# A change to a kernel

A Trainium2 kernel in raw Bass. Each change is traced through the code before it is run; then its result is given, and at the end why.

## The inputs

From the reference program:

~~~python
D_MODEL = 1024
BATCH = 1
SEQ = 512
DEPTH = 2
ATT_WIDTH = D_MODEL // 2
ATT_HEADS = 8
HEAD_DIM = ATT_WIDTH // ATT_HEADS
Q_BLOCK = 128
GMLP_WIDTH = D_MODEL // 4
GMLP_GROUPS = 4
GMLP_GROUP_DIM = GMLP_WIDTH // GMLP_GROUPS
CHUNK = 128
CONV_WIDTH = D_MODEL // 4
CONV_GROUPS = 4
CONV_K = 3
MIX_WIDTH = ATT_WIDTH + GMLP_WIDTH + CONV_WIDTH
SPLIT_SIZES = (ATT_WIDTH, ATT_WIDTH, ATT_WIDTH, ATT_HEADS,
               GMLP_WIDTH, GMLP_WIDTH,
               CONV_WIDTH, CONV_WIDTH, CONV_WIDTH)
IN_COLS = sum(SPLIT_SIZES)
PEER_HEADS = 8
N_KEYS = 128
N_EXPERTS = N_KEYS * N_KEYS
PEER_TOPK = 16
D_KEY = 256
D_HALF = D_KEY // 2
PEER_CHUNK = 128
EPS = 1e-6
kernel_name = "hybrid_fox_gmlp_conv_peer"
_drawn_inputs = setup_inputs
def setup_inputs(seed: int = 0) -> dict:
    key = jax.random.key(seed)
    ks = jax.random.split(key, 16)
    f32 = jnp.float32
    nrm = lambda k, shp: jax.random.normal(k, shp, dtype=f32)
    return {
        "x": nrm(ks[0], (BATCH, SEQ, D_MODEL)),
        "norm1_g": 1.0 + 0.05 * nrm(ks[1], (DEPTH, D_MODEL)),
        "w_in": nrm(ks[2], (DEPTH, D_MODEL, IN_COLS)) * D_MODEL ** -0.5,
        "b_forget": 3.0 + 0.5 * nrm(ks[3], (DEPTH, ATT_HEADS)),
        "sgu_norm_g": 1.0 + 0.05 * nrm(ks[4], (DEPTH, GMLP_WIDTH)),
        "w_spatial": nrm(ks[5], (DEPTH, GMLP_GROUPS, CHUNK, CHUNK)) * CHUNK ** -0.5,
        "b_spatial": 1.0 + 0.1 * nrm(ks[6], (DEPTH, GMLP_GROUPS, CHUNK)),
        "conv_w": nrm(ks[7], (DEPTH, CONV_K, CONV_WIDTH)) * CONV_K ** -0.5,
        "mix_norm_g": 1.0 + 0.05 * nrm(ks[8], (DEPTH, MIX_WIDTH)),
        "w_out": nrm(ks[9], (DEPTH, MIX_WIDTH, D_MODEL)) * MIX_WIDTH ** -0.5,
        "norm2_g": 1.0 + 0.05 * nrm(ks[10], (DEPTH, D_MODEL)),
        "w_query": nrm(ks[11], (DEPTH, D_MODEL, PEER_HEADS * D_KEY)) * D_MODEL ** -0.5,
        "sub_keys": nrm(ks[12], (DEPTH, 2, N_KEYS, D_HALF)) * D_HALF ** -0.5,
        "expert_u": nrm(ks[13], (DEPTH, N_EXPERTS, D_MODEL)) * D_MODEL ** -0.5,
        "expert_v": nrm(ks[14], (DEPTH, N_EXPERTS, D_MODEL)) * PEER_HEADS ** -0.5,
        "final_g": 1.0 + 0.05 * nrm(ks[15], (D_MODEL,)),
    }
def setup_inputs(seed=0):
    import zlib
    import numpy as np
    out = dict(_drawn_inputs(seed))
    spreads = {}
    factors = {}
    for name, (base, spread) in spreads.items():
        noise = np.random.default_rng([zlib.crc32(name.encode()), seed]).standard_normal(out[name].shape)
        drawn = base * np.exp(spread * noise) if base else spread * noise
        out[name] = __import__('jax').numpy.asarray(drawn.astype(out[name].dtype))
    for name, factor in factors.items():
        out[name] = (out[name] * factor).astype(out[name].dtype)
    return out
~~~

## The kernel

This version passes the check below. Parts that the changes do not touch are left out, as marked.

~~~python
from contextlib import ExitStack
from itertools import accumulate, chain
import concourse.bass as bass
from concourse import mybir
ALU = mybir.AluOpType
ACT = mybir.ActivationFunctionType
AX = mybir.AxisListType
F32 = mybir.dt.float32
BF16 = mybir.dt.bfloat16
U32 = mybir.dt.uint32
P = 128
HALF = P // 2
# ... lines 13 to 15 left out
COLS = 256
FOUR = 4
PAIR = 512
NBUF = 9
UNITBUF = 3
RING = 4
SIDE = 2
GROUP = 1
WARM_START, WARM_NORM = 12, 3
# ... lines 25 to 30 stand in the diff
GATE_STEPS = 6
SECOND_HEAD, SECOND_CHUNK = (0, 2), (10, 3)
REST = 20
LEAST = 400
UNIT_LOAD = 1500
P_STEP, PV_STEP, OUT_STEP, AT_STEP, ATT_TAIL = 2, 4, 5, 6, 7
def trunk_kernel(nc, x_d, norm1_g, w_in, b_forget, sgu_g, w_spatial, b_spatial, conv_w, mix_g, w_out,
                 norm2_g, w_query, sub_keys, uv, final_g, out_d):
    L = norm1_g.shape[0]
    T, D = x_d.shape
    TILES = T // P
    DC = D // P
    H = b_forget.shape[1]
    AW = D // 2
    DH = AW // H
    GW = sgu_g.shape[1]
# ... lines 47 to 49 left out
    CC = CW // P
# ... lines 51 to 53 left out
    NE = uv.shape[0] // L
    PH = w_query.shape[3] // 2 // P
    UNITS = 2 * PH
    K = 16
    SLOTS = PH * K
    HC = 2
    CHUNKS = PH // HC
    CS = HC * K
# ... lines 62 to 66 left out
    runs = [[0], [1], list(range(2, TILES))], [list(range(a, a + 2)) for a in range(0, TILES, 2)]
    passes = [(l, tiles) for l in range(L) for tiles in runs[min(l, 1)]]
    NP = len(passes)
    MT = max(len(tiles) for _, tiles in passes)
    first_seq = [sum(len(tiles) for _, tiles in passes[:p]) for p in range(NP + 1)]
    tile_of = [t for _, tiles in passes for t in tiles]
    pass_of = [p for p, (_, tiles) in enumerate(passes) for t in tiles]
    def opens_layer(p):
        return p == 0 or passes[p - 1][0] != passes[p][0]
    inputs = [list(tiles) for _, tiles in passes]
    for p in range(1, NP - 1):
        if len(inputs[p]) == 1 and passes[p - 1][0] == passes[p][0] == passes[p + 1][0]:
            inputs[p], inputs[p + 1] = inputs[p] + inputs[p + 1], []
    in_seq = [sum(map(len, inputs[:p])) for p in range(NP + 1)]
    MI = max(map(len, inputs))
    def wide(p):
        return len(inputs[p]) > len(passes[p][1])
# ... lines 84 to 114 left out
        same = [m for m in range(n) if homes[m] == homes[n]]
# ... lines 116 to 144 left out
    OUT_PARTS = {"OC": (2, AC + GC, DC), "OG": (1, AC, AC + GC), "OA": (0, 0, AC)}
# ... lines 146 to 173 left out
    place, at = {}, 0
# ... lines 175 to 198 left out
    def step_weights(p):
        nt, ni, tiles = len(passes[p][1]), len(inputs[p]), passes[p][1]
# ... lines 201 to 210 left out
        for name, f in out_order:
            n = out_steps(nt, name)
            _, lo, hi = OUT_PARTS[name]
# ... lines 214 to 224 left out
    def first_slot(p):
        return first_seq[p] * SLOTS
    NSLOTS = first_slot(NP)
# ... lines 228 to 251 left out
    def sums_by_tensor(n):
        return sum(not on_vector(m) for m in range(n))
# ... lines 254 to 256 left out
        seq = r // CHUNKS
        if r <= 1:
            return SECOND_HEAD if r == 0 else SECOND_CHUNK
        if seq in first_seq and r % CHUNKS == 0:
# ... lines 261 to 273 left out
    def chunk_no(seq, c):
        return CHUNKS * seq + c
    ctx = ExitStack()
    with ctx:
        def sb(name, shape, dt=F32):
            return ctx.enter_context(nc.sbuf_tensor(name, shape, dt))
        def sem(name):
            return ctx.enter_context(nc.semaphore(name))
        banks = [ctx.enter_context(nc.psum_tensor(f"bank{n}", [P, 512], F32)) for n in range(RING)]
        heads = [ctx.enter_context(nc.psum_tensor(f"heads{n}", [P, 512], F32)) for n in range(2)]
        acc = [ctx.enter_context(nc.psum_tensor(f"acc{n}", [P, 512], F32)) for n in range(2)]
        x = sb("x", [P, TILES, D])
        arena = sb("arena", [P, NBUF, 2 * D])
        diag = sb("diag", [P, NBUF, HALF])
        wring = [sb(f"unit{n}", [P, DC * COLS]) for n in range(UNITBUF)]
        wf = sb("wf", [P, DC, H])
        h_rows = sb("h", [P, 3 * D + DC * MT * P])
        mixC = sb("mixC", [P, CC, MT * P])
        gain = sb("gain", [P, D])
        scores = sb("scores", [P, 2, UNITS, KEYS])
        kT = sb("kT", [P, AC, T])
        v_nat = sb("v_nat", [P, TILES, AW])
        qT = sb("qT", [P, AC, MT * P])
        ug = sb("ug", [P, MT, 2 * GW])
# ... lines 298 to 302 left out
        onehot = sb("onehot", [P, CS * K])
        small = sb("small", [P, 320])
        ident = sb("ident", [P, P])
        identc = sb("identc", [P, HALF])
# ... lines 307 to 319 left out
        iota = sb("iota", [P, K])
        gate = sb("gate", [P, 2, SLOTS])
        eidx = sb("eidx", [P, 2, SLOTS], U32)
        dots = sb("dots", [P, BODY])
        gelu = sb("gelu", [P, BODY])
# ... lines 325 to 330 stand in the diff
                n *= s
            v = region[:, at:at + n]
            if len(shape) == 2:
                v = v.rearrange("p (a b) -> p a b", a=shape[0])
            return v, at + n
        h_nat = [h_rows[:, a * D:(a + 1) * D] for a in (0, 2, 1)]
        hT = h_rows[:, 3 * D:].rearrange("p (c n) -> p c n", c=DC)
        hT3 = h_rows[:, 2 * D:].rearrange("p (c n) -> p c n", c=DC)
        rflat = region[:]
        zpad, y_cv, c_c, vn, zf, h_in, q_in, g_in, mix = {}, {}, {}, {}, {}, {}, {}, {}, {}
        for p in range(NP):
            n, nt, at = len(inputs[p]), len(passes[p][1]), 0
# ... lines 343 to 349 left out
            else:
                vn[p], at = cut(rflat, 2 * FOUR * MT * P, [nt, GW])
                assert at <= 2576, at
            h_in[p] = [hT[:, :, i * P:(i + 1) * P] for i in range(min(n, MT))]
            q_in[p] = [qT[:, :, i * P:(i + 1) * P] for i in range(nt)]
            g_in[p] = [ug[:, i, :] for i in range(nt)]
            mix[p] = [mixC[:, :, i * P:(i + 1) * P] for i in range(nt)]
            if wide(p):
                q0 = first_seq[p]
                own = scores[:, q0 % 2, :, :].rearrange("p u k -> p (u k)")
                c_c[p], at = cut(own, 0, [CC, n * P])
                mix[p] = [cut(own, at, [CC, P])[0]]
                assert q0 % 3 == 1
                h_in[p] = [hT3[:, :, i * P:(i + 1) * P] for i in range(n)]
                q_in[p] = [ug[:, 1, :].rearrange("p (c n) -> p c n", c=AC)]
# ... lines 365 to 368 left out
        for p in range(NP):
            width = T if p else P * (1 + max(passes[p][1]))
# ... lines 371 to 374 left out
        def gates(p):
            if len(g_in[p]) == 1:
                return g_in[p][0].unsqueeze(1)
            return (ug[:] if inputs[p] else h_nat[first_seq[p] % 3].rearrange("p (i n) -> p i n", i=MT))
        qy, _ = cut(rflat, 0, [FOUR, 2 * MT * P])
        junk, _ = cut(rflat, 0, [D])
        o_att = ug
        fin, _ = cut(h_rows[:, 3 * D:], 0, [MT, D])
        sflat = small[:]
        at = 0
        vals, at = cut(sflat, at, [2 * HC, K])
        kidx, at = cut(sflat, at, [2 * HC, K])
        top, at = cut(sflat, at, [HC, K])
        tidx, at = cut(sflat, at, [HC, K])
        tsel, at = cut(sflat, at, [CS])
        tself, at = cut(sflat, at, [CS])
        epart, at = cut(sflat, at, [2, CS])
        assert at <= 320
        kidx, tidx, tsel = kidx.bitcast(U32), tidx.bitcast(U32), tsel.bitcast(U32)
        cand, _ = cut(onehot[:], 0, [K * K])
        ss, r1 = stat[:, 84:84 + MI], stat[:, 88:88 + MI]
        ssc = stat[:, 92:92 + MT]
        ss2, r2 = stat[:, 4:6], stat[:, 96:96 + L * TILES]
        ssm, rm = stat[:, 8:14], stat[:, 14:20]
        gs, gr = stat[:, 20:28], stat[:, 28:36]
        nmax = stat[:, 36:38]
        rsum, rinv = stat[:, 40:56], stat[:, 56:72]
        dn = stat[:, 72:74]
        ssf, rf = stat[:, 76:80], stat[:, 80:84]
        s_xin = [sem(f"x_tile{t}_loaded") for t in range(TILES)]
# ... lines 405 to 411 left out
        s_early = [sem(f"unit_in_slot{n}_loaded") for n in range(NBUF)]
# ... lines 413 to 422 left out
        s_rms = sem("inverse_rms_ready")
# ... lines 424 to 441 left out
        s_land = [sem(f"slot_landed{n}") for n in range(NBUF)]
        s_dot = sem("dot_ready")
        s_ge = sem("expert_gelu_ready")
        s_wt = sem("expert_weight_ready")
        s_dg = sem("diag_ready")
        s_used = sem("slots_summed_by_tensor")
        s_vsum = sem("slots_summed_by_vector")
# ... lines 449 to 454 stand in the diff
            return (banks + acc)[k]
        def wait_free(eng, p, *key):
            k, n = turn(p, *key)
            if n:
                eng.wait_ge(free[k], n)
            return (banks + acc)[k]
# ... lines 461 to 467 left out
        def wait_summed(eng, n):
            if on_vector(n):
                eng.wait_ge(s_vsum, sums_by_vector(n + 1))
            else:
                eng.wait_ge(s_used, sums_by_tensor(n + 1))
        def unit_no(p, *key):
            return units.index((p, *key))
        def unit_rows(n):
            where, k = homes[n]
            return wring[k][:] if where == "ring" else arena[:, k, :]
# ... lines 478 to 480 left out
        def wait_unit_used(eng, p, name, f, half):
# ... lines 482 to 489 left out
            elif half is None:
                key = conv_turns(name, len(inputs[p]))[-1]
            else:
                key = together(name, f, len(passes[p][1] if name == "QY" else inputs[p]))[-1]
            wait_full(eng, p, *key)
        def wait_unit(eng, p, *key):
# ... lines 496 to 499 left out
            if key[2] is None:
                return unit_rows(n).rearrange("p (c n) -> p c n", c=DC)
            return unit_rows(n).rearrange("p (c n) -> p c n", c=DC // 2)
        squares_before = [in_seq[p] + 3 * first_seq[p] for p in range(NP + 1)]
        roots_before = [3 * p + sum(len(tiles) > 0 for tiles in inputs[:p]) for p in range(NP + 1)]
        def idle(n):
            for _ in range(n):
# ... lines 507 to 513 left out
        def advance(work, n, count):
            for _ in range(n):
                if next(work, None) is None:
                    return
                count[0] += 1
        block = ctx.enter_context(nc.Block())
        @block.sync
        def _(sp):
            def load_unit(p, name, f, half):
                l, n = passes[p][0], unit_no(p, name, f, half)
                if unit_before(n):
                    wait_unit_used(sp, *unit_before(n))
# ... lines 526 to 531 left out
                width = D if name == "O" else COLS if half is None else PAIR
                rows = slice(0, DC) if half is None else slice(half * DC // 2, (half + 1) * DC // 2)
                if name == "O":
                    rows, f = slice(2 * f, 2 * f + 2), 0
                elif name == "QY" and p:
                    width, rows = FOUR * COLS, slice(2 * half, 2 * half + 2)
                sp.dma_start(unit_rows(n).rearrange("p (c n) -> p c n", n=width),
                             w[l, :, rows, o + f * COLS:o + f * COLS + width]).then_inc(unit_loaded(n), 16)
            def load_forget(p):
                if p:
                    wait_full(sp, made_by(p - 1), "ZF")
                sp.dma_start(wf[:], w_in[passes[p][0], :, :, O_F:O_F + H]).then_inc(s_wf, 16)
            def load_layer(p):
                l = passes[p][0]
                if p:
                    wait_full(sp, p - 1, "GM")
                    sp.wait_ge(s_scored, NQ * p)
                    sp.wait_ge(s_vn, p)
                sp.dma_start(wsp[:], w_spatial[l]).then_inc(s_layer, 16)
                sp.dma_start(sgu_b[:], sgu_g[l:l + 1, :].broadcast_to([P, GW])).then_inc(s_layer, 16)
                sp.dma_start(keysT[:], sub_keys[l]).then_inc(s_layer, 16)
            def load_gain(p):
                if p:
                    sp.wait_ge(s_h, 2 * first_seq[p])
                l = passes[p][0]
                sp.dma_start(gain[:], norm2_g[l:l + 1, :].broadcast_to([P, D])).then_inc(s_gain, 16)
            def load_x(t):
                sp.dma_start(x[:, t, :], x_d[t * P:(t + 1) * P, :]).then_inc(s_xin[t], 16)
            for t in passes[0][1]:
                load_x(t)
            for p in range(NP):
                if p and inputs[p]:
                    load_forget(p)
                for k, key in enumerate(units_of[p]):
                    load_unit(p, *key)
                    if p == 0 and k == 0:
                        sp.dma_start(g1[:], norm1_g.rearrange("l (c p) -> p l c", p=P),
                                     allow_slow_non_contiguous=True).then_inc(s_g1, 16)
                    if p == 0 and k == 1:
                        load_forget(0)
                        sp.dma_start(bf[:], b_forget.rearrange("l h -> h l"), allow_slow_non_contiguous=True).then_inc(s_const, 16)
                    if p == 0 and k == 4:
                        sp.dma_start(mixg[:], mix_g.rearrange("l p c -> p l c")).then_inc(s_const, 16)
                        sp.dma_start(bsp[:], b_spatial.rearrange("l p g -> p l g")).then_inc(s_const, 16)
                        sp.dma_start(cw[:], conv_w.rearrange("l p a c -> p l a c")).then_inc(s_const, 16)
                    if k == (UNITBUF - 1 if p else 5) and opens_layer(p):
                        load_layer(p)
                    if key == ("K", 0, 1) and opens_layer(p):
                        load_gain(p)
                    if p == 0 and key == ("O", 3, None):
                        for t in range(TILES):
                            if t not in passes[0][1]:
# ... lines 584 to 594 stand in the diff
            nc.gpsimd.memset(causal[:], 0.0).then_inc(s_setup, 1)
            nc.gpsimd.memset(ones[:], 1.0).then_inc(s_setup, 1)
            nc.gpsimd.memset(neghalf[:], -0.5).then_inc(s_setup, 1)
            nc.gpsimd.iota(iota[:], pattern=[[1, K]], base=0, channel_multiplier=0,
                           allow_small_or_imprecise_dtypes=True).then_inc(s_setup, 1)
# ... lines 600 to 606 left out
            for j in range(2):
                own = slice(j * HALF, (j + 1) * HALF)
                pool.wait_ge(s_setup, 8 + j)
                nc.gpsimd.tensor_copy(identc[own, :], ident[own, own]).then_inc(s_setup, 1)
            pool.wait_ge(s_setup, 10)
            roots = [0]
            def inverse_roots(dst):
                roots[0] += 1
                pool.wait_ge(s_ms, roots[0])
                nc.gpsimd.tensor_tensor(dst, dst, neghalf[:, 0:dst.shape[1]], ALU.pow).then_inc(s_rms, 1)
            def mixer_roots():
                inverse_roots(rm)
                yield from idle(3)
            def dense(p):
                l, tiles = passes[p]
                nt, ni = len(tiles), len(inputs[p])
                if ni:
                    yield from idle(3)
                    inverse_roots(r1[:, 0:ni])
                    yield from idle(NORM_STEPS - 3 + GAP + 3 * ni)
                else:
                    yield 1
                    inverse_roots(gr[:, 0:nt * GG])
                    yield from idle(GATE_STEPS - 1 + GAP)
                def input_products(names):
                    for name, f in names:
                        for e in range(unit_steps(ni)):
                            if (name, e) == ("CC", 1):
                                inverse_roots(gr[:, 0:nt * GG])
# ... lines 636 to 640 left out
                first, other = order_in(p)
                yield from input_products(first)
# ... lines 643 to 651 left out
                inverse_roots(r2[:, first_seq[p]:first_seq[p] + nt])
                yield from idle(GAP - 3)
                yield from idle(NQ * unit_steps(nt) + tail_steps(p))
            def final(t):
                yield from idle(3)
                inverse_roots(rf[:, t:t + 1])
                yield from idle(5)
            def last_norms(p):
                for t in range(TILES):
                    if t not in passes[p][1]:
                        yield from final(t)
            work, count = all_steps(dense, last_norms), [0]
            advance(work, steps_ahead(), count)
            for n in range(NSLOTS):
                advance(work, due(n - POOL_LAG) - count[0], count)
                seq, j = n // SLOTS, n % SLOTS
                if j % CS == 0 and n:
                    pool.wait_ge(s_idx, HC * (chunk_no(seq, j // CS) + 1))
                elif n == 0:
                    pool.wait_ge(s_first, 1)
                elif n in (K // 2, K):
                    pool.wait_ge(s_idx, n // K + 1)
                if n >= NBUF:
                    wait_summed(pool, n - NBUF)
# ... lines 676 to 687 stand in the diff
            def step(ins):
                steps[0] += 1
                ins.then_inc(s_act, 1)
                act.wait_ge(s_act, steps[0])
            def bank_view(b, shape):
# ... lines 693 to 701 left out
            def square(src, out, total):
# ... lines 703 to 705 left out
                nc.scalar.activation(out[:, 0:src.shape[1]], src, ACT.Square, accum_out=total).then_inc(s_sq, 1)
            def gate_exp(nth, seq, lo, hi):
                act.wait_ge(s_rms, roots_before[pass_of[seq] + 1])
                act.wait_ge(s_gexp, nth + 1)
                nc.scalar.activation(top[:, lo:hi, :], top[:, lo:hi, :], ACT.Exp, scale=r2[:, seq:seq + 1]).then_inc(s_sc, 1)
            roots = [0]
            def dense(p):
                l, tiles = passes[p]
# ... lines 714 to 716 left out
                for i, t in enumerate(inputs[p]):
                    if l == 0:
                        act.wait_ge(s_xin[t], 16)
                    else:
                        act.wait_ge(s_xe, first_seq[0] + (l - 1) * TILES + t + 1)
                    square(x[:, t, :], junk, ss[:, i:i + 1])
                if ni:
                    yield from idle(6)
                    act.wait_ge(s_rms, roots_before[p] + 1)
# ... lines 726 to 730 left out
                first, other = order_in(p)
                def square_conv():
                    act.wait_ge(s_cv, in_count(p))
                    nc.scalar.activation(c_c[p], y_cv[p], ACT.Square).then_inc(s_cvsq, 1)
                def input_products(names):
                    for name, f in names:
                        for e in range(unit_steps(ni)):
                            if (name, f, e) == (*first[0], 0):
# ... lines 739 to 789 left out
                def attention():
                    for s in range(nt * H + ATT_TAIL):
                        if s < nt * H:
# ... lines 793 to 798 left out
                            ins = nc.scalar.activation(prob[p][:, s % 2, 0:W], b[:, 0:W], ACT.Exp, bias=nmax[:, s % 2:s % 2 + 1],
                                                       accum_out=rsum[:, i * H + h:i * H + h + 1])
# ... lines 801 to 810 left out
                            copy_out(probT[p][:, v % 2, 0:(tiles[v // H] + 1) * P], p, "P", v)
# ... lines 812 to 828 left out
                def take_scores(c):
                    act.wait_ge(s_scored, NQ * p + c + 1)
                    for i in range(nt):
                        seq = q0 + i
                        if c == 0 and seq >= 2:
                            act.wait_ge(s_idx, HC * (chunk_no(seq - 2, CHUNKS - 1) + 1))
# ... lines 835 to 871 left out
            def final(t):
                act.wait_ge(s_xe, (L - 1) * TILES + t + 1)
                square(x[:, t, :], junk, ssf[:, t:t + 1])
                yield from idle(8)
            def last_norms(p):
                for t in range(TILES):
                    if t not in passes[p][1]:
                        yield from final(t)
            act.wait_ge(s_setup, 10)
            nc.scalar.activation(junk16[:, 0:2], ones[:], ACT.Square)
            work, count = all_steps(dense, last_norms), [0]
            advance(work, steps_ahead(), count)
            for n in range(0, NSLOTS, GROUP):
                seq, j, b = n // SLOTS, n % SLOTS, n % BODY
                for g in range(GROUP):
                    advance(work, due(n + g - ACT_LAG) - count[0], count)
                    for r in routes(n + g):
                        if exp_slot(r) == n + g:
                            gate_exp(gates_no(r), r // CHUNKS, 0 if r else 1, HC)
                if n == 0:
                    act.wait_ge(s_gates, 1)
                elif n == K:
# ... lines 894 to 899 stand in the diff
                                     scale=r2[:, seq:seq + 1]).then_inc(s_ge, GROUP)
                act.wait_ge(s_ge, n + GROUP)
                for g in range(GROUP):
                    nc.scalar.activation(wts[:, b + g:b + g + 1], gelu[:, b + g:b + g + 1], ACT.Copy,
                                         scale=gate[:, seq % 2, j + g:j + g + 1]).then_inc(s_wt, 1)
                if on_vector(n):
                    continue
                act.wait_ge(s_wt, n + GROUP)
                if n >= NBUF:
                    wait_summed(act, n - NBUF)
                for g in range(GROUP):
# ... lines 911 to 918 stand in the diff
            steps = [0]
            def step(ins):
                steps[0] += 1
                ins.then_inc(s_vec, 1)
                dve.wait_ge(s_vec, steps[0])
# ... lines 924 to 928 left out
            roots = [0]
            def mean_square(dst, src, width):
                return V.tensor_scalar(dst, src, 1.0 / width, EPS, ALU.mult, ALU.add)
            def ask_roots(ins):
                ins.then_inc(s_ms, 1)
                roots[0] += 1
            def ask_exp(lo, hi):
                step(V.tensor_copy(dn[:, lo:hi], top[:, lo:hi, 0]))
                V.tensor_tensor(top[:, lo:hi, :], top[:, lo:hi, :], dn[:, lo:hi].unsqueeze(2).broadcast_to([P, hi - lo, K]),
                                ALU.subtract).then_inc(s_gexp, 1)
            def take_gates(seq, c, lo, hi, nth):
                dve.wait_ge(s_sc, nth + 1)
                step(V.tensor_reduce(dn[:, lo:hi], top[:, lo:hi, :], AX.X, ALU.add))
                step(V.reciprocal(dn[:, lo:hi], dn[:, lo:hi]))
                V.tensor_tensor(gate[:, seq % 2, c * CS + lo * K:c * CS + hi * K].rearrange("p (h k) -> p h k", h=hi - lo),
                                top[:, lo:hi, :], dn[:, lo:hi].unsqueeze(2).broadcast_to([P, hi - lo, K]),
                                ALU.mult).then_inc(s_gates, 1)
# ... lines 946 to 954 left out
            def first_head(l, seq):
# ... lines 956 to 963 left out
                step(V.tensor_tensor(s.rearrange("p (a b) -> p a b", a=W),
                                     vals[:, 0, 0:W].unsqueeze(2).broadcast_to([P, W, W]),
                                     vals[:, 1, 0:W].unsqueeze(1).broadcast_to([P, W, W]), ALU.add))
# ... lines 967 to 982 left out
            def eight_numbers(l, seq, at, width):
# ... lines 984 to 986 left out
                for half in range(2):
# ... lines 988 to 995 left out
                    step(V.tensor_tensor(oh, oh, epart[:, half, 0:width].unsqueeze(1).broadcast_to([P, W, width]), ALU.mult))
                    step(V.tensor_reduce(epart[:, half, K:K + W], oh, AX.X, ALU.add))
                number = epart[:, 0, K:K + W]
                step(V.scalar_tensor_tensor(out=number, in0=number, scalar=float(KEYS), in1=epart[:, 1, K:K + W],
                                            op0=ALU.mult, op1=ALU.add))
                step(V.tensor_scalar(number, number, float(l * NE), None, ALU.add))
                return V.tensor_copy(eidx[:, seq % 2, at:at + W], number)
            def topk_head(seq, h, k):
# ... lines 1004 to 1014 left out
                step(V.tensor_tensor(s.rearrange("p (a b) -> p a b", a=K),
                                     vals[:, 2 * k, :].unsqueeze(2).broadcast_to([P, K, K]),
                                     vals[:, 2 * k + 1, :].unsqueeze(1).broadcast_to([P, K, K]), ALU.add))
# ... lines 1018 to 1025 left out
            def expert_numbers(l, seq, c, lo, hi):
                n, k = hi - lo, slice(lo * K, hi * K)
# ... lines 1028 to 1030 left out
                for half in range(2):
# ... lines 1032 to 1037 left out
                    ep = epart[:, half, k]
# ... lines 1039 to 1041 left out
                    step(V.tensor_tensor(oh, iota[:].unsqueeze(1).broadcast_to([P, n * K, K]),
                                         self.unsqueeze(2).broadcast_to([P, n * K, K]), ALU.is_equal))
                    yield 1
                    step(V.tensor_tensor(oh4, oh4, ep3.unsqueeze(2).broadcast_to([P, n, K, K]), ALU.mult))
                    yield 1
                    step(V.tensor_reduce(ep, oh, AX.X, ALU.add))
                    yield 1
# ... lines 1049 to 1054 stand in the diff
                l, tiles = passes[p]
                nt, t0, q0 = len(tiles), tiles[0], first_seq[p]
                ni = len(inputs[p])
                N, M = nt * P, ni * P
                done = squares_before[p]
                q = made_by(p)
                def square_v():
                    wait_freed(dve, q, "G", len(inputs[q]) - 1 if not ni else nt - 1)
                    step(V.tensor_tensor(vn[p], gates(p)[:, :, GW:2 * GW], gates(p)[:, :, GW:2 * GW], ALU.mult))
                def ask_gate_roots():
                    step(V.tensor_reduce(gs[:, 0:nt * GG], vn[p].rearrange("p i (g d) -> p (i g) d", g=GG),
                                         AX.X, ALU.add))
                    ask_roots(mean_square(gr[:, 0:nt * GG], gs[:, 0:nt * GG], GD))
                def norm_v():
                    dve.wait_ge(s_rms, roots[0])
                    dve.wait_ge(s_layer, 16 * 3 * (l + 1))
                    step(V.tensor_tensor(vn[p].rearrange("p i (g d) -> p i g d", g=GG),
                                         gates(p)[:, :, GW:2 * GW].rearrange("p i (g d) -> p i g d", g=GG),
                                         gr[:, 0:nt * GG].rearrange("p (i g) -> p i g", i=nt).unsqueeze(3)
                                         .broadcast_to([P, nt, GG, GD]), ALU.mult))
                    V.tensor_tensor(vn[p], vn[p], sgu_b[:].unsqueeze(1).broadcast_to([P, nt, GW]), ALU.mult)\
                     .then_inc(s_vn, 1)
                if ni:
                    yield from idle(3)
                    dve.wait_ge(s_sq, done + ni)
                    ask_roots(mean_square(r1[:, 0:ni], ss[:, 0:ni], D))
# ... lines 1081 to 1090 left out
                for i in range(ni):
                    for f in range(2):
                        b = wait_full(dve, p, "T1", i, f)
                        is_free(V.tensor_tensor(h_in[p][i][:, f * 4:(f + 1) * 4, :],
                                                b[:].rearrange("p (c n) -> p c n", c=4),
                                                g1[:, l, f * 4:(f + 1) * 4].unsqueeze(2).broadcast_to([P, 4, P]),
                                                ALU.mult), p, "T1", i, f)
                        yield 1
                if ni:
# ... lines 1100 to 1104 left out
                    is_free(V.tensor_scalar(z0, b[0:H, 0:M], bf[:, l:l + 1], None, ALU.add), p, "ZF")
                    wait_freed(dve, p, "ZF")
                    V.scalar_tensor_tensor(out=z1, in0=z0, scalar=-1.0, in1=z0, op0=ALU.mult, op1=ALU.min).then_inc(s_zf, 1)
                    yield 1
                last = unit_steps(ni) - 1
                first, other = order_in(p)
                def input_products(names):
                    for name, f in names:
                        for e in range(unit_steps(ni)):
# ... lines 1114 to 1162 left out
                            if (name, e) == ("CB", last):
                                y = y_cv[p]
                                if wide(p):
# ... lines 1166 to 1171 left out
                                    V.tensor_tensor(mix[p][0], y[:, :, 0:P],
                                                    mixg[:, l, AC + GC:DC].unsqueeze(2).broadcast_to([P, CC, P]),
                                                    ALU.mult).then_inc(s_cv, 1)
                                else:
# ... lines 1176 to 1179 left out
                                    V.tensor_tensor(mixC[:, :, 0:M], y, mixg[:, l, AC + GC:DC].unsqueeze(2).broadcast_to([P, CC, M]),
                                                    ALU.mult).then_inc(s_cv, 1)
                            yield 1
                def gates_out():
                    b = wait_full(dve, p, "GM")
                    for g in range(GG):
                        sl = slice(g * GD, (g + 1) * GD)
                        u = gates(p)[:, :, sl]
                        ins = V.scalar_tensor_tensor(out=u, in0=b[:, 0:nt * GW].rearrange("p (i n) -> p i n", i=nt)[:, :, sl],
# ... lines 1189 to 1193 left out
                    if wide(p):
                        b = wait_full(dve, p, "CS")
                        V.tensor_copy(ssm[:, 4:5], b[:, 0:1])
                        is_free(V.tensor_copy(ssc[:, 0:ni - 1], b[:, 1:ni]), p, "CS")
                    elif ni:
                        b = wait_full(dve, p, "CS")
                        is_free(V.tensor_copy(ssm[:, 4:4 + nt], b[:, 0:nt]), p, "CS")
# ... lines 1201 to 1205 left out
                def attention():
                    for s in range(nt * H + ATT_TAIL):
# ... lines 1208 to 1224 left out
                        if s == nt * H + ATT_TAIL - 1:
                            dve.wait_ge(s_sq, done + ni + 2 * nt)
                            wait_freed(dve, q, "CS")
# ... lines 1228 to 1235 left out
                def attention_rows(i):
                    b = wait_full(dve, p, "AT", i)
                    is_free(V.tensor_tensor(hT[:, 0:AC, i * P:(i + 1) * P], b[:].rearrange("p (c n) -> p c n", c=AC),
                                            mixg[:, l, 0:AC].unsqueeze(2).broadcast_to([P, AC, P]), ALU.mult),
                            p, "AT", i)
                yield from input_products(first)
# ... lines 1242 to 1246 left out
                dve.wait_ge(s_rms, roots[0])
                for name, f in out_order:
                    cols, k = slice(f * COLS, (f + 1) * COLS), OUT_PARTS[name][0]
# ... lines 1250 to 1254 left out
                    for i, t in enumerate(tiles):
                        xs = x[:, t, cols]
                        ins = V.scalar_tensor_tensor(out=xs, in0=b[:, i * COLS:(i + 1) * COLS],
                                                     scalar=rm[:, 2 * k + i:2 * k + i + 1], in1=xs,
                                                     op0=ALU.mult, op1=ALU.add)
# ... lines 1260 to 1265 left out
                    if name == "OA" and f % 2:
# ... lines 1267 to 1269 left out
                        cols = slice((f - 1) * COLS, (f + 1) * COLS)
                        for i, t in enumerate(tiles):
                            V.tensor_tensor(h_nat[(q0 + i) % 3][:, cols], x[:, t, cols], gain[:, cols],
                                            ALU.mult).then_inc(s_h, 1)
# ... lines 1274 to 1276 left out
                ask_roots(mean_square(r2[:, q0:q0 + nt], ss2[:, 0:nt], D))
                yield from idle(GAP - 3)
                yield from idle(2 * unit_steps(nt))
                if p == 0:
                    first_head(l, 0)
                    ask_exp(0, 1)
                    take_gates(0, 0, 0, 1, 0)
                yield from idle((NQ - 2) * unit_steps(nt) + tail_steps(p))
            def add_experts(seq, t):
# ... lines 1286 to 1293 stand in the diff
                step(V.tensor_tensor(x[high, t, first], acc[1][high, :], x[high, t, first], ALU.add))
                dve.nop().then_inc(s_xe, 1)
            def add_weighted(n):
                t = tile_of[n // SLOTS]
                dve.wait_ge(s_wt, n + 1)
                if sums_by_vector(n):
                    dve.wait_ge(s_vsum, sums_by_vector(n))
                V.scalar_tensor_tensor(out=x[:, t, :], in0=arena[:, n % NBUF, D:2 * D], scalar=wts[:, n % BODY:n % BODY + 1],
                                       in1=x[:, t, :], op0=ALU.mult, op1=ALU.add).then_inc(s_vsum, 1)
            def final(t):
                yield from idle(3)
                dve.wait_ge(s_sq, squares_before[NP] + t + 1)
                ask_roots(mean_square(rf[:, t:t + 1], ssf[:, t:t + 1], D))
                yield from idle(3)
                dve.wait_ge(s_rms, roots[0])
                dve.wait_ge(s_gain, 16 * (L + 1))
                if t >= MT:
                    dve.wait_ge(s_st[t % MT], 16 * (t // MT))
                V.scalar_tensor_tensor(out=fin[:, t % MT, :], in0=x[:, t, :], scalar=rf[:, t:t + 1],
                                       in1=gain[:], op0=ALU.mult, op1=ALU.mult).then_inc(s_out, 1)
                yield from idle(2)
            def last_norms(p):
                for t in range(TILES):
                    if t not in passes[p][1]:
                        yield from final(t)
            work, count = all_steps(dense, last_norms), [0]
            advance(work, steps_ahead(), count)
            plan = {}
            for n in range(NSLOTS):
                seq, j = n // SLOTS, n % SLOTS
                for r in routes(n):
                    if n == route_at(r)[0]:
                        plan[r] = routing(passes[0][0] + r // CHUNKS // TILES, r // CHUNKS, r % CHUNKS)
                    for _ in range(route_at(r)[1]):
                        next(plan[r], None)
                advance(work, due(n - DVE_LAG) - count[0], count)
                dve.wait_ge(s_land[n % NBUF], 16 * (n // NBUF + 1))
                uu = arena[:, n % NBUF, 0:D]
                V.tensor_tensor_reduce(out=uu, in0=uu, in1=h_nat[seq % 3], scale=1.0, scalar=0.0,
                                       op0=ALU.mult, op1=ALU.add,
                                       accum_out=dots[:, n % BODY:n % BODY + 1]).then_inc(s_dot, 1)
                if n >= VEC_LAG and on_vector(n - VEC_LAG):
# ... lines 1336 to 1346 stand in the diff
                return nc.tensor.matmul(out, lhsT, rhs, start=start, stop=stop)
            def dense(p):
                l, tiles = passes[p]
                nt, t0, q0 = len(tiles), tiles[0], first_seq[p]
                N = nt * P
# ... lines 1352 to 1355 left out
                def forget_logits(steps):
                    pe.wait_ge(s_wf, 16 * in_count(p))
                    b = wait_free(pe, p, "ZF")
                    for c in range(DC):
                        ins = mm(b[0:H, 0:M], wf[:, c, :], h_all[:, c, :], c == 0, c == DC - 1)
# ... lines 1361 to 1366 left out
                else:
                    yield from idle(NORM_STEPS)
                    for i, t in enumerate(inputs[p]):
                        pe.wait_ge(s_drs, in_seq[p] + i + 1)
                        for f in range(2):
                            b = wait_free(pe, p, "T1", i, f)
                            for c in range(4):
                                ins = mm(b[:, c * P:(c + 1) * P], x[:, t, (f * 4 + c) * P:(f * 4 + c + 1) * P], drs[:, i, :],
# ... lines 1375 to 1385 left out
                def product(name):
# ... lines 1387 to 1389 left out
                    for j in range(2):
# ... lines 1391 to 1393 left out
                        for c in range(DC):
                            lo = j * M if len(keys) == 1 else 0
                            ins = mm(b[:, lo:lo + M], w[:, c, j * P:(j + 1) * P], h_all[:, c, :], c == 0, c == DC - 1)
# ... lines 1397 to 1440 left out
                first, other = order_in(p)
# ... lines 1442 to 1447 left out
                def gates_out():
# ... lines 1449 to 1457 left out
                    if ni:
                        pe.wait_ge(s_cvsq, in_count(p))
                        b = wait_free(pe, p, "CS")
# ... lines 1461 to 1557 left out
                if p == 0:
                    wait_freed(pe, p, "CS")
# ... lines 1560 to 1593 left out
                def unit_scores(c):
# ... lines 1595 to 1597 left out
                    b = heads[c % 2]
                    for i in range(nt):
                        for u in range(2):
                            ins = mm(b[:, (2 * i + u) * KEYS:(2 * i + u + 1) * KEYS],
# ... lines 1602 to 1605 left out
                if p:
                    for c in range(0, NQ, FOUR):
                        for e, _ in enumerate(four_heads(c)):
# ... lines 1609 to 1616 left out
                for c in range(0, NQ, 2):
                    e = 0
                    for _ in pair("QY", c):
# ... lines 1620 to 1629 left out
            def keep_clock(n):
                for _ in range(n):
                    mm(acc[1][:, 0:P], ident[:], ident[:], True, True)
            pe.wait_ge(s_setup, 10)
            keep_clock(WARM_START)
            work, count = all_steps(dense, no_norms), [0]
            advance(work, steps_ahead(), count)
            for n in range(NSLOTS):
                advance(work, due(n) - count[0], count)
                seq, j = n // SLOTS, n % SLOTS
                if j == 0 and seq:
                    pe.wait_ge(s_xe, seq)
# ... lines 1642 to 1647 stand in the diff
                        cols = rows if f == 0 else 1 - rows
# ... lines 1649 to 1657 stand in the diff
    import concourse.bacc as bacc
    from concourse.bass_utils import run_bass_kernel_spmd as run
    def chunked(w):
        l, d, n = w.shape
        return w.reshape(l, d // P, P, n).transpose(0, 2, 1, 3)
    L, D = norm1_g.shape
    arrays = {
        "x": x.reshape(-1, D),
# ... lines 1666 to 1677 left out
        "uv": np.concatenate([expert_u, expert_v], axis=2).reshape(-1, 2 * D),
        "final_g": final_g,
# ... lines 1680 to 1690 left out
~~~

## The check

Each version is built for the chip and then run in the instruction-level simulator with its race detector on. The run must end, and the outputs must be finite and agree with the reference within bounds. A version can fail by a data race, a semaphore race, a deadlock, NaN or inf, wrong values, a read of memory that it has not written, or a refusal by the build. The simulator fills memory that was never written with NaN and refuses most reads of bytes that still belong to an earlier tile.

## Change 1, to the kernel above

~~~diff
--- before.py
+++ after.py
@@ -25,6 +25,7 @@
 BODY = 9
 ACT_LAG, DVE_LAG, POOL_LAG = 3, 3, 8
 ADD_AT = 1
+ROWS_AT, NORM_AT, APART = 8, 24, 2
 VEC_LAG = 2
 NORM_STEPS = 12
 GAP = 10
@@ -325,6 +326,8 @@
         wts = sb("wts", [P, BODY])
         stat = sb("stat", [P, 112])
         neghalf = sb("neghalf", [P, 16])
+        apart_no = sb("apart_no", [P, 2 * APART], U32)
+        uv_halves = uv.rearrange("e (h d) -> (e h) d", h=2)
         def cut(region, at, shape):
             n = 1
             for s in shape:
@@ -449,6 +452,23 @@
         s_xe = sem("x_with_experts")
         s_out = sem("final_ready")
         s_st = [sem(f"stored{n}") for n in range(MT)]
+        s_apart = [sem(f"last_values_landed{n}") for n in range(APART)]
+        s_gsw = sem("crossed_gain_loaded")
+        s_first_half = sem("first_half_summed")
+        s_lsq = sem("last_squares_ready")
+        s_lms = sem("last_squares_crossed")
+        s_fin = sem("last_rows_ready")
+        s_lst = [sem(f"last_rows_stored{n}") for n in range(2)]
+        last_seq = NSLOTS // SLOTS - 1
+        t_last = tile_of[last_seq]
+        low, high = slice(0, HALF), slice(HALF, P)
+        first, second = slice(0, D // 2), slice(D // 2, D)
+        gsw = ug
+        lsq, lrf = stat[:, 104:106], stat[:, 106:108]
+        def parts_of(rows):
+            return [(low, (low, high)[rows], (first, second)[rows]), (high, (low, high)[rows], (second, first)[rows])]
+        def values_apart(n):
+            return n >= NSLOTS - APART
         def wait_full(eng, p, *key):
             k, n = turn(p, *key)
             eng.wait_ge(full[k], n + 1)
@@ -584,11 +604,24 @@
                                 load_x(t)
             sp.wait_ge(s_h, 2 * first_seq[NP])
             sp.dma_start(gain[:], final_g.rearrange("(a d) -> a d", a=1).broadcast_to([P, D])).then_inc(s_gain, 16)
-            for t in range(TILES):
+            for rows in range(2):
+                for own, _, cols in parts_of(rows):
+                    sp.dma_start(gsw[own, rows, :], final_g.rearrange("(a d) -> a d", a=1)[:, cols].broadcast_to([HALF, D // 2])
+                                 ).then_inc(s_gsw, 16)
+            for t in range(TILES - 1):
+                if t == TILES - 2:
+                    sp.wait_ge(s_dot, NSLOTS)
                 sp.wait_ge(s_out, t + 1)
                 sp.dma_start(out_d[t * P:(t + 1) * P, :], fin[:, t % MT, :]).then_inc(s_st[t % MT], 16)
+            for rows in range(2):
+                sp.wait_ge(s_fin, rows + 1)
+                own, tokens, cols = parts_of(rows)[0]
+                sp.dma_start(out_d[t_last * P:(t_last + 1) * P, :][tokens, cols], fin[own, t_last % MT, (first, second)[rows]]
+                             ).then_inc(s_lst[0], 16)
             for t in range(MT):
-                sp.wait_ge(s_st[t], 16 * len(range(t, TILES, MT)))
+                sp.wait_ge(s_st[t], 16 * len(range(t, TILES - 1, MT)))
+            for k in range(2):
+                sp.wait_ge(s_lst[k], 16 * 2)
         @block.gpsimd
         def _(pool):
             nc.gpsimd.memset(ident[:], 0.0).then_inc(s_setup, 1)
@@ -676,12 +709,23 @@
                 else:
                     wait_unit_used(pool, *last_in_slot(n))
                 pool.nop(nofuse=True)
+                if n == first_slot(NP) - SLOTS + NORM_AT + BODY + 5:
+                    advance(final(t_last - 1), 10 ** 6, count)
+                if values_apart(n):
+                    nc.gpsimd.indirect_dma_start(
+                        arena[:, n % NBUF, 0:D], None, uv_halves,
+                        bass.IndirectOffsetOnAxis(ap=apart_no[:, n - NSLOTS + APART:n - NSLOTS + APART + 1], axis=0)).then_inc(s_land[n % NBUF], 16)
+                    continue
                 nc.gpsimd.indirect_dma_start(
                     arena[:, n % NBUF, :], None, uv,
                     bass.IndirectOffsetOnAxis(ap=eidx[:, seq % 2, j:j + 1], axis=0)).then_inc(s_land[n % NBUF], 16)
+            for n in range(NSLOTS - APART, NSLOTS):
+                k = n - NSLOTS + APART
+                nc.gpsimd.indirect_dma_start(
+                    arena[:, n % NBUF, D:2 * D], None, uv_halves,
+                    bass.IndirectOffsetOnAxis(ap=apart_no[:, APART + k:APART + k + 1], axis=0)).then_inc(s_apart[k], 16)
             advance(work, 10 ** 6, count)
-            for t in passes[NP - 1][1]:
-                advance(final(t), 10 ** 6, count)
+            inverse_roots(lrf)
         @block.scalar
         def _(act):
             steps = [0]
@@ -894,6 +938,8 @@
                     act.wait_ge(s_gates, gates_no(0) + 1)
                 elif j % CS == 0:
                     act.wait_ge(s_gates, gates_no(chunk_no(seq, j // CS)) + 1)
+                if n == first_slot(NP) - SLOTS + NORM_AT:
+                    advance(final(t_last - 1), 10 ** 6, count)
                 group = slice(b, b + GROUP)
                 act.wait_ge(s_dot, n + GROUP)
                 nc.scalar.activation(gelu[:, group], dots[:, group], ACT.Gelu_apprx_tanh,
@@ -911,8 +957,15 @@
                     nc.scalar.activation(diag[:, (n + g) % NBUF, :], identc[:], ACT.Copy,
                                          scale=wts[:, b + g:b + g + 1]).then_inc(s_dg, 1)
             advance(work, 10 ** 6, count)
-            for t in passes[NP - 1][1]:
-                advance(final(t), 10 ** 6, count)
+            for rows in range(2):
+                act.wait_ge((s_first_half, s_used)[rows], (1, sums_by_tensor(NSLOTS))[rows])
+                nc.scalar.activation(junk[:, (first, second)[rows]], acc[rows][:], ACT.Square,
+                                     accum_out=lsq[:, rows:rows + 1]).then_inc(s_lsq, 1)
+            for rows in range(2):
+                act.wait_ge(s_fin, rows + 1)
+                own, tokens, cols = parts_of(rows)[1]
+                nc.scalar.dma_start(out_d[t_last * P:(t_last + 1) * P, :][tokens, cols], fin[own, t_last % MT, (first, second)[rows]]
+                                    ).then_inc(s_lst[1], 16)
         @block.vector
         def _(dve):
             V = nc.vector
@@ -1049,6 +1102,10 @@
                 step(V.scalar_tensor_tensor(out=epart[:, 0, k], in0=epart[:, 0, k], scalar=float(KEYS),
                                             in1=epart[:, 1, k], op0=ALU.mult, op1=ALU.add))
                 step(V.tensor_scalar(epart[:, 0, k], epart[:, 0, k], float(l * NE), None, ALU.add))
+                if seq == last_seq and c == CHUNKS - 1:
+                    step(V.tensor_scalar(epart[:, 1, 0:APART], epart[:, 0, CS - APART:CS], 2.0, None, ALU.mult))
+                    step(V.tensor_scalar(epart[:, 1, APART:2 * APART], epart[:, 1, 0:APART], 1.0, None, ALU.add))
+                    step(V.tensor_copy(apart_no[:], epart[:, 1, 0:2 * APART]))
                 V.tensor_copy(eidx[:, seq % 2, c * CS + lo * K:c * CS + hi * K], epart[:, 0, k]).then_inc(s_idx, n)
                 dve.wait_ge(s_idx, HC * chunk_no(seq, c) + hi)
             def dense(p):
@@ -1286,8 +1343,6 @@
                 dve.wait_ge(s_used, sums_by_tensor((seq + 1) * SLOTS))
                 if sums_by_vector((seq + 1) * SLOTS):
                     dve.wait_ge(s_vsum, sums_by_vector((seq + 1) * SLOTS))
-                low, high = slice(0, HALF), slice(HALF, P)
-                first, second = slice(0, D // 2), slice(D // 2, D)
                 V.tensor_tensor(x[low, t, first], acc[0][low, :], x[low, t, first], ALU.add)
                 V.tensor_tensor(x[high, t, second], acc[1][low, :], x[high, t, second], ALU.add)
                 V.tensor_tensor(x[low, t, second], acc[0][high, :], x[low, t, second], ALU.add)
@@ -1336,11 +1391,21 @@
                     add_weighted(n - VEC_LAG)
                 if j == ADD_AT and seq:
                     add_experts(seq - 1, tile_of[seq - 1])
+                if seq == last_seq and j == NORM_AT:
+                    ending = final(t_last - 1)
+                if seq == last_seq and j >= NORM_AT:
+                    next(ending, None)
             assert all(next(r, None) is None for r in plan.values())
-            add_experts(NSLOTS // SLOTS - 1, tile_of[-1])
             advance(work, 10 ** 6, count)
-            for t in passes[NP - 1][1]:
-                advance(final(t), 10 ** 6, count)
+            dve.wait_ge(s_used, sums_by_tensor(NSLOTS))
+            dve.wait_ge(s_lms, 1)
+            ask_roots(mean_square(lrf, heads[0][:, 0:2], D))
+            dve.wait_ge(s_rms, roots[0])
+            dve.wait_ge(s_gsw, 16 * 4)
+            dve.wait_ge(s_st[t_last % MT], 16 * (t_last // MT))
+            for rows in range(2):
+                V.scalar_tensor_tensor(out=fin[:, t_last % MT, (first, second)[rows]], in0=acc[rows][:], scalar=lrf[:, rows:rows + 1],
+                                       in1=gsw[:, rows, :], op0=ALU.mult, op1=ALU.mult).then_inc(s_fin, 1)
         @block.tensor
         def _(pe):
             def mm(out, lhsT, rhs, start, stop):
@@ -1642,6 +1707,13 @@
                 if on_vector(n):
                     continue
                 pe.wait_ge(s_dg, sums_by_tensor(n + 1))
+                if values_apart(n):
+                    pe.wait_ge(s_apart[n - NSLOTS + APART], 16)
+                if n == first_slot(NP) - SLOTS + ROWS_AT:
+                    for rows in range(2):
+                        for own, _, cols in parts_of(rows):
+                            nc.tensor.matmul(acc[rows][own, :], identc[parts_of(rows)[0][1], :],
+                                             x[parts_of(rows)[0][1], t_last, cols], start=False, stop=False, skip_group_check=True)
                 for rows in range(2):
                     for f in range(2):
                         own = slice(rows * HALF, (rows + 1) * HALF)
@@ -1649,9 +1721,17 @@
                         ins = nc.tensor.matmul(acc[rows][cols * HALF:(cols + 1) * HALF, :], diag[own, n % NBUF, :],
                                                arena[own, n % NBUF, D + f * 512:D + (f + 1) * 512],
                                                start=j == 0, stop=j == SLOTS - 1, skip_group_check=True)
+                    if n == NSLOTS - 1 and rows == 0:
+                        ins.then_inc(s_first_half, 1)
                 ins.then_inc(s_used, 1)
             advance(work, 10 ** 6, count)
             assert count[0] == sum(pass_steps(p) for p in range(NP)), count
+            pe.wait_ge(s_lsq, 2)
+            for to in (low, high):
+                for own in (low, high):
+                    ins = nc.tensor.matmul(heads[0][to, 0:2], identc[own, :], lsq[own, :], start=own is low, stop=own is high,
+                                           skip_group_check=True)
+            ins.then_inc(s_lms, 1)
 def kernel(x, norm1_g, w_in, b_forget, sgu_norm_g, w_spatial, b_spatial, conv_w, mix_norm_g, w_out,
            norm2_g, w_query, sub_keys, expert_u, expert_v, final_g):
     import numpy as np
~~~

### Trace

**Step 1. Hunks in order.**
1. Constants `ROWS_AT, NORM_AT, APART = 8, 24, 2`.
2. SBUF `apart_no` [P,4] U32; DRAM view `uv_halves`.
3. Seven semaphore groups; `gsw = ug`; `lsq`, `lrf` in `stat` 104:108; `parts_of`, `values_apart`.
4. Sync: four gain loads into `gsw`; stores of tiles 0 to 2; two last stores on `s_lst[0]`.
5. Pool: `final(t_last - 1)` moved into the loop; split gathers; `inverse_roots(lrf)`.
6. Scalar: `final(t_last - 1)` moved into the loop.
7. Scalar tail: squares of `acc` into `lsq`; two stores on `s_lst[1]`.
8. Vector: `apart_no` built through `epart[:, 1, 0:4]`.
9. Slices hoisted out of `add_experts`.
10. Vector: `final(2)` stepped per slot; last `add_experts` removed; tail writes `fin` from `acc`.
11. Tensor: `s_apart` wait; x added into `acc`.
12. Tensor: `s_first_half`; `lsq` crossed into `heads[0]`.

**Step 2. Numbers.** TILES = 4, L = 2. The passes are [0],[1],[2,3],[0,1],[2,3], so `first_seq` = 0,1,2,4,6,8, MT = 2. SLOTS = 128, NSLOTS = 1024, `last_seq` = 7, `t_last` = 3, CS = 32, CHUNKS = 4. The trigger slots are: x matmul 904, scalar final 920, pool final 934. Slots 1022 and 1023 use arena rows 5 and 6. `stat` has 112 columns and `r2` ends at 104, so 104:108 is free among the printed names. `ug` is [P,2,512], which fits `gsw[own, rows, :]` with D/2 = 512.

**Step 3. Gain loads into `ug`.** Can they overwrite live gates or `o_att`? Sync first passes `s_h >= 16`, raised by the vector `h_nat` writes of pass 4 after the OG and OA products, which consume gate and attention outputs. The readers of `ug` are partly left out; the printed dataflow puts them upstream of `s_h`. The tail waits `s_gsw >= 64`, the full count of four DMAs, so partial counts cannot meet it.

**Step 4. `final(2)` across three engines.** Scalar at 920 waits `s_xe >= 4+2+1 = 7`, raised by `add_experts(6)` at vector slot 897, and the square brings `s_sq` to `squares_before[NP] + 3`. Vector calls `next` from j = 24: three idles, then at n = 923 the `s_sq` wait and `ask_roots`, then at n = 926, after `dot(926)`, the wait on `s_rms`. Pool raises it at n = 934. Is there a cycle? Pool at 934 first runs `wait_summed(925)`, which needs `dot(925)`, issued before vector blocks. If 925 is on vector, `add_weighted(925)` would be issued at n = 927 (VEC_LAG = 2), behind the blocked wait. If `idle(n)` yields n times, `ask_roots` falls on the fourth `next` (923) and the `s_rms` wait on the seventh (926). `on_vector` is left out. The sum `NORM_AT + BODY + 5` needs a recount: 896 + 24 + 9 + 5 = 934, and 934 − 9 = 925. The deciding fact is whether 924 or 925 is a vector slot: `add_weighted(924)` is issued at n = 926 before `next(ending)`, so only 925 is exposed. The printed lines do not show a cycle, nor exclude one.

**Step 5. Root counts.** Vector and pool each run `last_norms` for tiles 0 and 1, then `final(2)`, then `lrf`, provided `work` has passed those norms by slot 920; `due` is left out. Sync stores tile 2 after `s_dot >= 1024` and `s_out >= 3`. Final waits: `s_st[0]` 32 (tiles 0, 2), `s_st[1]` 16, each `s_lst` 32. The vector tail waits `s_st[1] >= 16` before reusing `fin[:, 1]`. All counts are reachable.

**Step 6. Split gathers.** `apart_no` holds 2e, 2e', 2e+1, 2e'+1 for the last two slots, below 65536 and exact in fp32. It is written by `step` before the `s_idx` increment that pool waits on at j = 96. `epart[:, 1]` was consumed by the earlier `scalar_tensor_tensor` step. The value gathers follow `wait_summed(1013)` and `wait_summed(1014)` on pool, and tensor waits `s_apart[k] >= 16`. If 1022 or 1023 were a vector slot the wait would be missing, but the loop never reaches `add_weighted` for them, so the passing code needs them on tensor.

**Step 7. x added at n = 904.** `parts_of(0)` gives (low, low, first), (high, low, second); `parts_of(1)` gives (low, high, second), (high, high, first). These match the four removed adds in `add_experts`. `start=False` accumulates on bits set at j = 0. Is `x[:, 3]` complete? If `add_weighted` touches tile 3 in seq 7 after 904, those sums are lost and can race with the matmul; that depends on the unprinted `on_vector`, so no finding rests on it.

**Step 8. Scalar reads of `acc`.** `acc[0]` is read after `s_first_half`, attached to its last matmul, while tensor writes `acc[1]`, another bank. `acc[1]` is read after `s_used` is full. `ins` for rows 1 carries `s_used` only, so no instruction has two increments. Vector reads `acc` after `s_lms`, which follows `s_lsq >= 2`, so the engines never share a bank. `junk` lies in `region`, last written by the scalar square at 920, long ordered by `s_ge` waits on that engine.

**Step 9. Crossing matmuls into `heads[0]`.** The four matmuls are:
- out low, operands partitions 0 to 63, start;
- out low, operands 64 to 127, accumulate;
- out high, operands 0 to 63, start;
- out high, operands 64 to 127, accumulate.

The arithmetic is right: column 0 gives `lsq[m,0] + lsq[m+64,0]`, the full square sum of low token m, on both halves; column 1 does so for high tokens. The second `start` clears only quadrants 2 and 3.

Are the writes ordered? The Trainium skill, "TensorE: Matmul & The Clock Gate", states that the row tile comes from the partition where the operands start, so matmuls 1 and 2 sit in row tiles 0 and 64, and that different row tiles run concurrently. Both write `heads[0][0:64, 0:2]`, the same bank, quadrants and bytes. The Trainium skill, "PSUM — Partial Sum Buffer", states that different row tiles cannot access one bank at the same time, that software must synchronise them, and that such writes gave an error or silently wrong sums at one or two columns. No wait and no increment stands between these four instructions; only the last carries `s_lms`. The existing loop avoids this: `acc[rows]` takes operands from one `own` only, and the x matmuls use one row half per bank. Here the two row tiles meet in one bank on every schedule.

**Step 10. Remaining places.** `lrf` is [P,2] against `neghalf[:, 0:2]`, both SBUF, legal for pool. The tail `scalar_tensor_tensor` has one PSUM tensor input, and `gsw` and `lrf` start at partition 0. `fin[own, 1, first]` holds `acc[0]`: low half goes to (low, first), high half to (low, second), matching `parts_of(0)`; rows 1 matches likewise. Semaphores grow by nine and SBUF by 16 bytes. `s_fin` values 1 and 2 come from one engine in order.

**Step 11. Weighing.** The one fault shown by printed lines is step 9: unsynchronised tensor writes from two row tiles into one bank of `heads[0]`, present on every schedule, at the end of the run. The cycle of step 4 and the lost sums of step 7 are only possible and hang on `on_vector`. The forecast is a PSUM bank conflict, with a pass as the next likeliest result if the detector accepts tensor queue order there.

Verdict before the run: it fails with a data race (chance of passing: 40 in 100).

### Result

The version failed with a data race.

~~~text
PsumBankConflict: PSUM bank conflict (core 0): PE WRITE(heads0) and the earlier PE WRITE(heads0) both use PSUM bank 4, partitions 0-31, and nothing orders them: the earlier instruction is PE instruction #6332 and engine PE is only synchronized with PE instructions through #6331. PSUM collision: two Tensor Engine matmuls from different row tiles (stationary operands at SBUF partitions 0 and 64, tiling mode 64x64) write the same PSUM bank quadrant (partitions 0-63 and 0-63) without ordering. The PE array runs different row tiles of one tiling mode concurrently; on trn2 this is NRT error 1004 (PSUM_COLLISION) at 4 or more fp32 columns per matmul and silently wrong sums at 1-2 columns.
Prior Instruction I-28025 :  PE Matmult wait:S[last_squares_ready]>=2 out=[dt.float32@heads0_set:[[512, 64], [1, 2]]] in=[dt.float32@stat_set+104:[[112, 64], [1, 2]], dt.float32@identc_set:[[64, 64], [1, 64]]] start_tensor_calc=True stop_tensor_calc=False tile_size=(64, 64) tile_position=(0, 0) 
Current Instruction I-28026 :  PE Matmult out=[dt.float32@heads0_set:[[512, 64], [1, 2]]] in=[dt.float32@stat_set+7272:[[112, 64], [1, 2]], dt.float32@identc_set+4096:[[64, 64], [1, 64]]] start_tensor_calc=False stop_tensor_calc=True tile_size=(64, 64) tile_position=(64, 0) 
~~~

## Trying a fix

Step 9 found it: I-28025 and I-28026 are its first two matmuls, row tiles 0 and 64, both writing partitions 0-63 of `heads0`. A repair must complete the low-operand writes before the high-operand ones, and count every write for the vector reader. The slot loop keeps one row tile per bank of `acc`.

~~~diff
--- before.py
+++ after.py
@@ -1399,5 +1399,5 @@
             advance(work, 10 ** 6, count)
             dve.wait_ge(s_used, sums_by_tensor(NSLOTS))
-            dve.wait_ge(s_lms, 1)
+            dve.wait_ge(s_lms, 4)
             ask_roots(mean_square(lrf, heads[0][:, 0:2], D))
             dve.wait_ge(s_rms, roots[0])
@@ -1728,9 +1728,10 @@
             assert count[0] == sum(pass_steps(p) for p in range(NP)), count
             pe.wait_ge(s_lsq, 2)
-            for to in (low, high):
-                for own in (low, high):
-                    ins = nc.tensor.matmul(heads[0][to, 0:2], identc[own, :], lsq[own, :], start=own is low, stop=own is high,
-                                           skip_group_check=True)
-            ins.then_inc(s_lms, 1)
+            for own in (low, high):
+                if own is high:
+                    pe.wait_ge(s_lms, 2)
+                for to in (low, high):
+                    nc.tensor.matmul(heads[0][to, 0:2], identc[own, :], lsq[own, :], start=own is low, stop=own is high,
+                                     skip_group_check=True).then_inc(s_lms, 1)
 def kernel(x, norm1_g, w_in, b_forget, sgu_norm_g, w_spatial, b_spatial, conv_w, mix_norm_g, w_out,
            norm2_g, w_query, sub_keys, expert_u, expert_v, final_g):
~~~

Both row-tile-0 writes increment `s_lms` before the tensor engine passes 2, so neither row-tile-64 write can meet them. Each `start` clears only its own two quadrants. The last two increments follow that wait, and the vector engine waits for all 4. The first fault stopped the run before the crossed sums, `lrf`, `fin` and the last stores were exercised. Their printed counts and layouts agree, so a second fault there is the smaller risk. Chance of passing: 86 in 100.

The patched version passed the check.

The run confirms that `pe.wait_ge(s_lms, 2)` orders the low-operand writes before the high-operand ones, and that the tail behind them ends with right values in the simulator; the patched version was not run on a chip. The patch cures the fault and keeps the whole change. The raised wait, `dve.wait_ge(s_lms, 4)`, was not tested alone. The sentence above that says what a repair "must" do is too strict. One full-height matmul for each `to` would leave no second row tile to order. Matmuls also complete in program order, so one increment on the last of the four, with the vector wait matched to it, would cover them all for the vector reader.

## Why change 1 failed

The rule is given by the message and by the Trainium skill, "PSUM — Partial Sum Buffer": different row tiles of one tiling mode may not write one bank × quadrant at once, and queue order does not separate them. Before the change, the slot loop was safe because each `acc[rows]` takes operands from one `own` half only. A chip would be harmed too: both sources speak of silently wrong sums at 1 to 2 columns, and these outputs have 2.

The trace in hindsight. Step 9 decided it, named the very pair, and holds. The words "the four removed adds in `add_experts`" in step 7 are wrong: the change removes only the last call of `add_experts`, and the adds inside it stay. The halves and columns that the step matches against them are right. Steps 4 and 7 left doubts that rested on the left-out `on_vector`, step 5 on `due`, and step 3 on left-out readers of `ug`. The patched version leaves those lines alone and passed, which closes these doubts for the simulator only.

To carry over. When a change adds matmuls that write one PSUM bank and quadrant with no wait between them, compare the start partitions of their SBUF operands. Operands at 0 and 64 are in different row tiles, and such writes, if of one tiling mode, need for example separate banks or quadrants, a semaphore wait or an explicit drain between them, or one full-height matmul in their place.
